# A change to a kernel

A Trainium2 kernel in raw Bass for eight cores. Each change is traced through the code before it is run; then its result is given, and at the end why.

## The inputs

From the reference program:

~~~python
D_MODEL = 1024
BATCH = 8
SEQ = 2048
DEPTH = 1
DEC_BATCH = 16
DEC_SEQ = 16
PAST_LEN = 4096
CHUNK = 64
WINDOW = 128
WIN_CHUNKS = WINDOW // CHUNK
N_HEADS = 16
N_KV_HEADS = 4
HEAD_DIM = 64
GROUP_REP = N_HEADS // N_KV_HEADS
ATTN_WIDTH = N_HEADS * HEAD_DIM
KV_WIDTH = N_KV_HEADS * HEAD_DIM
POOL_WINDOWS = (2, 4, 8, 16)
N_POOL_GROUPS = len(POOL_WINDOWS)
POOL_WIDTH = D_MODEL
POOL_GROUP = POOL_WIDTH // N_POOL_GROUPS
POOL_HIST = max(POOL_WINDOWS) - 1
N_BUCKETS = 32
MAX_DISTANCE = 128
EPS = 1e-6
NEG_INF = -1e30
SPLIT_SIZES = (ATTN_WIDTH, KV_WIDTH, KV_WIDTH, ATTN_WIDTH, POOL_WIDTH, POOL_WIDTH, D_MODEL, D_MODEL)
IN_WIDTH = sum(SPLIT_SIZES)
def setup_inputs(seed: int = 0) -> dict:
    key = jax.random.key(seed)
    ks = jax.random.split(key, 16)
    def nrm(k, shape, scale):
        return jax.random.normal(k, shape, jnp.float32) * scale
    return {
        "x_prompt": nrm(ks[0], (BATCH, SEQ, D_MODEL), 1.0),
        "x_sample": nrm(ks[1], (DEC_BATCH, DEC_SEQ, D_MODEL), 1.0),
        "state_attn_k": nrm(ks[2], (DEPTH, DEC_BATCH, WINDOW, N_KV_HEADS, HEAD_DIM), 1.0),
        "state_attn_v": nrm(ks[3], (DEPTH, DEC_BATCH, WINDOW, N_KV_HEADS, HEAD_DIM), 1.0),
        "state_pool": nrm(ks[4], (DEPTH, DEC_BATCH, POOL_HIST, POOL_WIDTH), 1.0),
        "norm_gain": 1.0 + nrm(ks[5], (DEPTH, D_MODEL), 0.1),
        "w_in": nrm(ks[6], (DEPTH, D_MODEL, IN_WIDTH), D_MODEL ** -0.5),
        "q_norm_gain": 1.0 + nrm(ks[7], (DEPTH, HEAD_DIM), 0.1),
        "k_norm_gain": 1.0 + nrm(ks[8], (DEPTH, HEAD_DIM), 0.1),
        "attn_sinks": nrm(ks[9], (DEPTH, N_HEADS), 1.0),
        "rel_bias": nrm(ks[10], (N_BUCKETS, N_HEADS), 0.5),
        "pool_w": nrm(ks[11], (DEPTH, N_POOL_GROUPS, POOL_GROUP, POOL_GROUP), POOL_GROUP ** -0.5),
        "pool_scale": 1.0 + nrm(ks[12], (DEPTH, POOL_WIDTH), 0.1),
        "w_attn_br": nrm(ks[13], (DEPTH, ATTN_WIDTH, D_MODEL), ATTN_WIDTH ** -0.5),
        "w_pool_br": nrm(ks[14], (DEPTH, POOL_WIDTH, D_MODEL), POOL_WIDTH ** -0.5),
        "w_out": nrm(ks[15], (DEPTH, D_MODEL, D_MODEL), D_MODEL ** -0.5),
    }
~~~

## The kernel

This version passes the check below. Parts that the changes do not touch are left out, as marked.

~~~python
from contextlib import ExitStack
import math
import numpy as np
import concourse.bass as bass
import concourse.mybir as mybir
from concourse.bass_utils import run_bass_kernel_spmd
F32 = mybir.dt.float32
BF16 = mybir.dt.bfloat16
ALU = mybir.AluOpType
AF = mybir.ActivationFunctionType
NCORES = 8
SEQ = 2048
D = 1024
NT = SEQ // 128
NTOK = SEQ + 32
NCH = 5
CH = NTOK // NCH
EPS = 1e-6
RING = 8
XS = 8
GORDER = (3, 2, 1, 0)
NG_GATES = 3
EARLY = 2
EARLY_TILES = (EARLY * CH + 127) // 128
NEW_TILES = [[t for t in range(NT + 1) if (c * CH + 127) // 128 <= t < (c * CH + CH + 127) // 128] for c in range(NCH)]
STORED = [(typ, i) for typ, n in (("k", 2), ("v", 2), ("q", 8), ("ag", 8), ("pu", 8), ("pg", 8), ("ma", 8), ("mp", 8),
                                  ("wa", 8), ("wp", 8), ("wo", 8), ("pw", 2)) for i in range(n)]
NBLK = len(STORED)
def cols(c):
    return slice(c * CH, (c + 1) * CH)
def tile_cols(t):
    return slice(t * 128, min((t + 1) * 128, NTOK))
class Banks:
    def __init__(self):
        self.n = [0] * 8
        self.i = 0
    def rot(self, lo, n):
        self.i += 1
        return self.use(lo + self.i % n)
    def use(self, b):
        self.n[b] += 1
        return (b, self.n[b])
def plan():
    bk = Banks()
    out = []
    def step(kind, *a, banks=(), blocks=()):
        out.append((kind, a, list(banks), list(blocks)))
    waiting = []
    nt = [0]
    def unit(typ, i, c):
        step("qa", typ, i, c, banks=[bk.rot(0, 5)], blocks=[(typ, i, 0)])
        flush()
        waiting.append((typ, i, c))
    def flush():
        while waiting:
            step("qb", *waiting.pop(), banks=[bk.use(5)])
    def turn():
        nt[0] += 1
        return bk.use(6 + nt[0] % 2)
    def xb(t):
        step("xb", t, banks=[turn()])
    def values(t):
        for sq in range(1 if t < NT else 2):
            step("v", t, sq, banks=[turn()], blocks=[("v", 0, 0), ("v", 1, 0)])
# ... lines 65 to 73 left out
        nxt = NEW_TILES[c + 1] if c + 1 < NCH else []
        old = NEW_TILES[c][3:] if c == 0 else NEW_TILES[c]
        for n, (typ, i) in enumerate([("k", 0), ("k", 1), ("q", 0), ("q", 1), ("q", 2), ("q", 3)]):
            unit(typ, i, c)
            for t in nxt[n:n + 1]:
                step("xa", t)
            for t in old[n:n + 1]:
                values(t)
            if n >= 2:
                for t in nxt[n - 2:n - 1]:
                    xb(t)
        if c == 0:
            step("setup", banks=[bk.use(5)])
    step("toeplitz")
    for i in range(4, 8):
        for c in range(NCH):
            unit("q", i, c)
    flush()
    def gate(typ, i, c):
        step("gate", typ, i, c, banks=[bk.rot(0, 8)], blocks=[(typ, i, 0)])
    for i in range(8):
        for c in range(NCH):
            gate("pg", i, c)
    def pool_parts(lo, n):
        its = [(lo + k, GORDER[(lo + k) // NCH], (lo + k) % NCH) for k in range(n)]
        for k in range(n + 2):
            if k < n:
                for j in range(2):
                    yield "pu", its[k] + (j,)
            if 0 < k <= n:
                yield "mix", its[k - 1]
            if k < n:
                yield "pre", its[k]
            if k > 1:
                yield "pool", its[k - 2]
    def pool_step(kind, a, banks):
        if kind == "pu":
            it, g, c, j = a
            step("pu", it, g, j, c, banks=[banks()], blocks=[("pu", 2 * g + j, 0)])
        elif kind == "pool":
            step("pool", *a, banks=[banks(), banks()])
        else:
            step(kind, *a)
        return kind in ("pu", "pool")
# ... lines 118 to 120 left out
    for kind, a in pool_parts(0, NG_GATES * NCH):
# ... lines 122 to 131 left out
    n_first = 2 * EARLY_TILES
    def dense_bank():
        return bk.rot(4, 4)
    def early_parts():
        for jb in range(8):
            for c in range(EARLY):
                for w in range(2):
                    yield "gm1", (jb, c, w)
            for c in range(EARLY):
                if c == 1:
                    yield "th", (jb,)
                for w in range(2):
                    if jb:
                        yield "br1", (jb - 1, c, w)
        for c in range(EARLY):
            for w in range(2):
                yield "br1", (7, c, w)
        for jb in range(8):
            for c in range(EARLY):
                yield "fin", (c, jb)
    def early_step(kind, a):
        if kind == "gm1":
            step("gm1", *a, banks=[dense_bank()], blocks=[(("ma", "mp")[a[2]], a[0], 0)])
        elif kind == "br1":
            step("br1", *a, banks=[dense_bank()], blocks=[(("wa", "wp")[a[2]], a[0], 0)])
        elif kind == "fin":
            step("fin", *a, banks=[dense_bank()], blocks=[("wo", a[1], 0)])
        else:
            step(kind, *a)
        return kind != "th"
    first = list(pool_parts(NG_GATES * NCH, (4 - NG_GATES) * NCH))
    later = list(early_parts())
    n_one, n_two = sum(k in ("pu", "pool") for k, a in first), sum(k != "th" for k, a in later)
    taken = [0]
    def fill(upto, parts, do):
        while parts and (taken[0] < upto or parts[0][0] == "th"):
            taken[0] += do(*parts.pop(0))
    pair = [(0, bk.n[0]), (1, bk.n[1])]
    def scores(item, kt):
        t = item[0]
        if t == 0 and kt == 0:
            return
        step("sc", *item, kt, banks=pair)
    def fill_at(x):
        if x <= 2 * n_first:
            fill(n_one * x / (2 * n_first), first, lambda k, a: pool_step(k, a, dense_bank))
        else:
            fill(n_one + (n_two - 4) * (x - 2 * n_first) / (2 * (len(items) - n_first)), later, early_step)
    scores(items[0], 0)
    scores(items[0], 1)
    for n, item in enumerate(items):
        if n == n_first:
            fill(n_one + 1, first, lambda k, a: pool_step(k, a, dense_bank))
            step("early")
            taken[0] = n_one
        if n + 1 < len(items):
            scores(items[n + 1], 0)
        fill_at(2 * n + 1)
        if n + 1 < len(items):
            scores(items[n + 1], 1)
        od = [bk.use(2), bk.use(3)]
        step("pv", *item, banks=od)
        step("norm", *item, banks=od)
        fill_at(2 * n + 2)
    fill(n_one + n_two + 1, later, early_step)
    step("residual")
    def merge(jb, c):
        step("gm", jb, c, banks=[bk.rot(0, 8), bk.rot(0, 8)], blocks=[("ma", jb, 1), ("mp", jb, 1)])
        step("br", jb, c, banks=[bk.rot(0, 8), bk.rot(0, 8)], blocks=[("wa", jb, 1), ("wp", jb, 1)])
    def final(c):
        for jb in range(8):
            step("fin", c, jb, banks=[bk.rot(0, 8)], blocks=[("wo", jb, 1)])
# ... lines 204 to 209 left out
def build_program():
    nc = bass.Bass("TRN2", target_bir_lowering=False, dynamic_dma_scratch_size=2048)
    def din(name, shape):
        return nc.dram_tensor(name, shape, F32, kind="ExternalInput").ap()
    def dout(name, shape):
        return nc.dram_tensor(name, shape, F32, kind="ExternalOutput").ap()
# ... lines 216 to 225 left out
    rb = din("rb", [32, 16])
# ... lines 227 to 235 left out
    scr = nc.dram_tensor("scr", [16, 128 * 384], F32, kind="Internal").ap()
    steps = plan()
    with ExitStack() as es:
        def sb(name, shape, dt):
            return es.enter_context(nc.sbuf_tensor(name, shape, dt))
        def sem(name):
            return es.enter_context(nc.semaphore(name))
        hT = sb("hT", [128, 8, NTOK], BF16)
        qm = sb("qm", [128, 8, NTOK], BF16)
# ... lines 245 to 253 left out
        xrx = sb("xrx", [128, 2, CH], F32)
        st = sb("st", [128, NT + 1, 4], F32)
        pout = sb("pout", [128, 8, 3, 15], F32)
        ident, bd_bf = cm[:, 0:128], cm[:, 128:256]
        qgcol, kgcol, psc8, sink_t, emask = pars[:, 0:1], pars[:, 1:2], pars[:, 10:18], pars[:, 18:34], pars[:, 34:37]
        mT = qm
        AT = 2080 + 2304 + 2048 + 256 + 256 + 256 + 2048 + 1024 + 1024
        PL = 832 + 3 * 928 + 2 * 928
        arena = sb("arena", [128, AT + PL], F32)
        off = [0]
        def carve(n_f32):
            o = off[0]
            off[0] += n_f32
            return arena[:, o:o + n_f32]
        kT = carve(2080).bitcast(BF16).rearrange("p (b n) -> p b n", b=2)
        vv = carve(2304).bitcast(BF16).rearrange("p (t c) -> p t c", t=18)
        E = carve(2048).bitcast(BF16).rearrange("p (a h q) -> p a h q", a=2, h=16)
        kTst = carve(256).bitcast(BF16).rearrange("p (s b k) -> p s b k", s=2, b=2)
        vst = carve(256).bitcast(BF16).rearrange("p (s c) -> p s c", s=2)
        hist = carve(256).rearrange("p (b s x) -> p b s x", b=8, s=2)
        pt = carve(2048).bitcast(BF16).rearrange("p (i f c) -> p i f c", i=4, f=2)
        praw = carve(1024).bitcast(BF16).rearrange("p (i f c) -> p i f c", i=2, f=2)
        dsb = carve(1024).rearrange("p (i c) -> p i c", i=2)
        mixed = carve(832).bitcast(BF16).rearrange("p (i j c) -> p i j c", i=2, j=2)
        U = carve(2784).rearrange("p (i j c) -> p i j c", i=3, j=2)
        A_, B_ = (carve(928).rearrange("p (j c) -> p j c", j=2) for _ in range(2))
        est = arena[:, AT - 4096:AT].rearrange("p (i c) -> p i c", i=4)
        th1 = arena[:, AT:AT + 1664].bitcast(BF16).rearrange("p (i w c) -> p i w c", i=2, w=4)
        tt = arena[:, AT + 1664:AT + 3328].rearrange("p (i w c) -> p i w c", i=2, w=2)
        z1 = arena[:, AT + 3328:AT + 4992].rearrange("p (w c) -> p w c", w=4)
        pwf = pw_sb[:, :, :].rearrange("p a c -> p (a c)").bitcast(F32)
        xr1 = [arena[:, AT + 4992:AT + 4992 + CH], pwf[:, 0:CH], pwf[:, CH:2 * CH], xrx[:, 0, :], xrx[:, 1, :]]
        xr = arena[:, 0:6 * 4 * CH].rearrange("p (i j c) -> p i j c", i=6, j=4)
        mo = 6 * 4 * CH
        th = arena[:, mo:mo + 2 * CH].bitcast(BF16).rearrange("p (i w c) -> p i w c", i=2, w=2)
        gpf = gp[:, :, :].rearrange("p b n -> p (b n)").bitcast(F32)
        gaf = ga[:, :, :].rearrange("p b n -> p (b n)").bitcast(F32)
        xbuf = gpf[:, 0:XS * 1024].rearrange("p (i c) -> p i c", i=XS)
        hp = gaf[:, 0:2048].bitcast(BF16).rearrange("p (i c) -> p i c", i=4)
        junk = gaf[:, 2048:2560].bitcast(BF16)
        gain_bc = gaf[:, 2560:3584]
        sqr = gaf[:, 3584:4416].bitcast(BF16).rearrange("p (i c) -> p i c", i=4)
        rst = gaf[:, 4416:4416 + 4 * CH].rearrange("p (i c) -> p i c", i=4)
# ... lines 297 to 305 left out
        psum = es.enter_context(nc.psum_tensor("psum", [128, 8 * 512], F32))
        pb = [psum[:, i * 512:(i + 1) * 512] for i in range(8)]
        pb01 = psum[:, 0:1024].rearrange("p (f c) -> p f c", f=2)
        filled = [sem("filled%d" % i) for i in range(8)]
        emptied = [sem("emptied%d" % i) for i in range(8)]
# ... lines 311 to 326 left out
        esink_done = sem("esink_done")
        stat = sem("stat")
        hp_done = sem("hp_done")
        sq_done = sem("sq_done")
        rs_done = sem("rs_done")
        kf_done = sem("kf_done")
        vo_done = sem("vo_done")
        kv_sent = sem("kv_sent")
        s_sent = sem("s_sent")
        toe = sem("toe")
        e_exp = sem("e_exp")
        e_done = sem("e_done")
        st_in = sem("st_in")
        hist_sem = sem("hist_sem")
        o_state = sem("o_state")
        sc_full = sem("sc_full")
        sc_gone = sem("sc_gone")
        pt_full = sem("pt_full")
        th_done = sem("th_done")
        ln_done = sem("ln_done")
        parts = sem("parts")
        rd_done = sem("rd_done")
        o_done = sem("o_done")
        ain = sem("ain")
        halo = sem("halo")
        sums = sem("sums")
        pu_mix = sem("pu_mix")
        po_done = sem("po_done")
        po_sent = sem("po_sent")
        mTd = sem("mTd")
        block = es.enter_context(nc.Block())
        at = {}
        for kind, a, banks, blocks in steps:
            at[(kind,) + a] = banks
        def full(key, i=-1):
            b, u = at[key][i]
            return filled[b], u
        def gone(key, i=-1):
            b, u = at[key][i]
            return emptied[b], u
        order, final_step = [], {}
        for si, (kind, a, banks, blocks) in enumerate(steps):
            for blk in blocks:
                if blk not in final_step:
                    order.append(blk)
                final_step[blk] = si
        number = {blk: i for i, blk in enumerate(order)}
        loads_at = {}
        for i in range(RING, len(order)):
            loads_at.setdefault(final_step[order[i - RING]] + 1, []).append(i)
        units = [a for kind, a, banks, blocks in steps if kind == "qb"]
        items = [a for kind, a, banks, blocks in steps if kind == "pv"]
        merges = [a[0:2] for kind, a, banks, blocks in steps if kind == "br" or (kind == "br1" and a[2] == 1)]
        early_fins = [a for kind, a, banks, blocks in steps if kind == "fin" and a[0] < EARLY]
        last_pool = [("pool",) + a for kind, a, banks, blocks in steps if kind == "pool"][-1]
        sums_at, n_sums = {}, 0
        for kind, a, banks, blocks in steps:
            if kind == "pre":
                n_sums += a[1] + (a[2] == 0)
                sums_at[a] = n_sums
        n_score, owner = {}, [None]
        for kind, a, banks, blocks in steps:
            if kind == "sc":
                n_score[a] = len(owner)
                owner.append(a[0:3])
        def ring_block(blk):
            return ring[:, number[blk] % RING, :].rearrange("p (k c) -> p k c", k=8)
        def item_shape(t, sq):
            return (t * 128, 128) if t < NT else (SEQ + 16 * sq, 16)
        def key_tile(t, sq, kb, kt, hf):
            h = slice(hf * 64, (hf + 1) * 64)
            g = slice((2 * kb + hf) * 64, (2 * kb + hf + 1) * 64)
            if t < NT:
                s = t - 1 + kt
                return kT[h, kb, s * 128:(s + 1) * 128], vv[:, s, g], 128
            if kt == 0:
                return kTst[h, sq, kb, :], vst[:, sq, g], 128
            return kT[h, kb, SEQ + 16 * sq:SEQ + 16 * sq + 16], vv[0:16, NT + sq, g], 16
        NX = NT + 1
        def x_load(e, t):
            n = 128 if t < NT else 32
            e.dma_start(out=xbuf[0:n, t % XS, :], in_=x[t * 128:t * 128 + n, :]).then_inc(x_in[t % XS], 16)
        def residual(e, n):
            c, jb = early_fins[n]
            e.dma_start(out=xr1[n % 5], in_=xT[2 * c + jb // 4, :, (jb % 4) * CH:(jb % 4 + 1) * CH]).then_inc(xr1_in[n % 5], 16)
        @block.sync
        def _(e):
# ... lines 414 to 416 left out
            for t in range(4, XS):
                x_load(e, t)
            e.dma_start(out=tb, in_=rb).then_inc(rb_in, 16)
            e.dma_start(out=G_sb, in_=cG).then_inc(rb_in, 16)
            e.dma_start(out=invc[:, :, :], in_=cINV.rearrange("p (a b) -> p a b", a=8)).then_inc(inv_in, 16)
            for kind, a, banks, blocks in steps:
# ... lines 423 to 427 left out
                elif kind == "toeplitz":
                    e.wait_ge(*gone(("setup",)))
                    e.dma_start(out=scr.rearrange("h (r i) -> h r i", i=384), in_=S_sb.unsqueeze(1).to_broadcast([16, 128, 384])).then_inc(s_sent, 16)
                    e.dma_start(out=hist, in_=hist_in).then_inc(hist_sem, 16)
# ... lines 432 to 434 left out
                                    in_=bass.AP(tensor=scr.tensor, offset=c0 + hh * 8 * 128 * 384, ap=[[383, 128], [128 * 384, 8], [1, 128]])).then_inc(toe, 16)
                    for bq in range(2):
                        e.dma_start(out=sko[bq], in_=skr[bq]).then_inc(o_state, 16)
                        e.dma_start(out=svo[bq], in_=sv[bq, 16:128, :]).then_inc(o_state, 16)
                    e.wait_ge(kf_done, 2)
                    e.dma_start(out=kn, in_=kf).then_inc(kv_sent, 16)
                    e.wait_ge(vo_done, 3)
                    e.dma_start(out=pv, in_=vo[:, 0, :]).then_inc(kv_sent, 16)
                    for bq in range(2):
                        e.dma_start(out=svn[bq], in_=vo[0:16, 1 + bq, :]).then_inc(kv_sent, 16)
                elif kind == "early":
                    e.wait_ge(pu_mix, 20)
                    e.wait_ge(halo, 20)
                    e.wait_ge(po_done, 8)
                    e.wait_ge(*full(last_pool))
                    e.dma_start(out=po, in_=pout[:, :, :, :]).then_inc(po_sent, 16)
                    for n in range(5):
                        residual(e, n)
                elif kind == "residual":
                    e.wait_ge(*full(("pv",) + items[-1]))
                    e.wait_ge(ain, len(items))
                elif kind == "br":
                    jb, c = a
                    if c == EARLY and jb < 6:
                        e.wait_ge(*gone(("br", jb, c)))
                        e.dma_start(out=xr[:, jb, :, :].rearrange("p j c -> p (j c)"), in_=xT[4 + jb]).then_inc(xr_in[jb], 16)
                elif kind == "fin":
                    c, jb = a
                    i = 2 * c + jb // 4
                    dst = yT[i, :, (jb % 4) * CH:(jb % 4 + 1) * CH]
                    e.wait_ge(*gone(("fin", c, jb)))
                    if c < EARLY:
                        n = early_fins.index(a)
# ... lines 468 to 473 left out
            for i in range(5):
                e.wait_ge(y1_sent[i], 16 * len(early_fins[i::5]))
            e.wait_ge(y_sent, 16 * 24)
            e.wait_ge(kv_sent, 16 * 4)
# ... lines 478 to 480 left out
        def _(e):
            def load(i):
                typ, j, _ = order[i]
                e.dma_start(out=ring[:, i % RING, :], in_=wts[STORED.index((typ, j))]).then_inc(w_in[i % RING], 16)
            e.dma_start(out=cm[:, :], in_=cM).then_inc(cm_in, 16)
            e.memset(ones_f, 1.0).then_inc(ones_done, 1)
# ... lines 487 to 493 left out
            for j in range(2):
                e.dma_start(out=pw_sb[:, j, :], in_=wts[STORED.index(("pw", j))]).then_inc(pw_in, 16)
            e.dma_start(out=kTst, in_=skT).then_inc(st_in, 16)
            e.dma_start(out=vst, in_=sv.rearrange("s t c -> t s c")).then_inc(st_in, 16)
            ns = 0
            n_m = 0
            for si, (kind, a, banks, blocks) in enumerate(steps):
# ... lines 501 to 504 left out
                if kind == "pre":
                    it, g, c = a
                    w, b0 = 2 << g, 2 * g
                    L = 432 if c < NCH - 1 else 464
# ... lines 509 to 538 left out
                    if c == 0:
                        F = A if g in (0, 2) else B
# ... lines 541 to 554 left out
        def _(e):
            n_q = n_n = n_m = 0
            e.dma_start(out=g_row, in_=ng).then_inc(gain_in, 16)
            for kind, a, banks, blocks in steps:
# ... lines 559 to 578 left out
                elif kind == "qa":
# ... lines 580 to 582 left out
                    if n_q > 4:
                        e.wait_ge(*full(("qb",) + units[n_q - 5]))
                    e.activation(out=sqr[:, n_q % 4, :], in_=pb[b][:, 0:CH], func=AF.Square).then_inc(sq_done, 1)
                elif kind == "qb":
                    b, u = banks[0]
                    i = units.index(a) + 1
                    e.wait_ge(filled[b], u)
                    if i > 4:
                        e.wait_ge(*gone(("qa",) + units[i - 5]))
                    e.activation(out=rst[:, i % 4, :], in_=pb[b][:, 0:CH], func=AF.Ln, bias=EPS).then_inc(emptied[b], 1)
                    e.wait_ge(emptied[b], u)
                    e.activation(out=rst[:, i % 4, :], in_=rst[:, i % 4, :], func=AF.Exp, scale=-0.5).then_inc(rs_done, 1)
                elif kind == "gate":
                    typ, i, c = a
                    b, u = banks[0]
                    e.wait_ge(filled[b], u)
                    if i == 0 and c == 0:
                        e.wait_ge(hp_done, NX)
                        e.wait_ge(*gone(("qa",) + units[-1]))
                        e.wait_ge(kv_sent, 16 * 4)
                        e.wait_ge(s_sent, 16)
                        e.wait_ge(parts, 7)
                    dst = (ga if typ == "ag" else gp)[:, i, cols(c)]
                    e.activation(out=dst, in_=pb[b][:, 0:CH], func=AF.Silu).then_inc(emptied[b], 1)
                elif kind == "bias":
                    for i, (ab, hh) in enumerate(((0, 0), (0, 1), (1, 0), (1, 1))):
                        e.wait_ge(toe, 16 * 4)
                        e.activation(out=E[:, ab, hh * 8:(hh + 1) * 8, :].rearrange("p h q -> p (h q)"), in_=est[:, i, :], func=AF.Exp).then_inc(e_exp, 1)
                elif kind == "sc":
                    t, sq, kb, kt = a
# ... lines 613 to 618 left out
                    elif n == 1:
                        e.wait_ge(e_exp, 4)
                    e.activation(out=praw[0:nk, n % 2, :, 0:4 * nq], in_=pb01[0:nk, :, 0:4 * nq], func=AF.Exp, scale=0.125).then_inc(sc_gone, 1)
                elif kind == "norm":
                    t, sq, kb = a
                    q0, nq = item_shape(t, sq)
                    b, u = banks[1]
                    n_n += 1
                    e.wait_ge(filled[b], u)
                    if n_n > 2:
                        e.wait_ge(ain, n_n - 2)
                    ds = dsb[:, n_n % 2, 0:4 * nq]
                    e.activation(out=ds, in_=pb[b][:, 0:4 * nq], func=AF.Ln).then_inc(emptied[b], 1)
                    e.wait_ge(emptied[b], u)
                    e.activation(out=ds, in_=ds, func=AF.Exp, scale=-1.0).then_inc(rd_done, 1)
                elif kind == "pu":
                    it, g, j, c = a
                    b, u = banks[0]
                    e.wait_ge(filled[b], u)
                    if it >= 3:
                        e.wait_ge(pu_mix, it - 2)
                        e.wait_ge(halo, it - 1)
                        e.wait_ge(po_done, 2 * ((it - 3 + 1) // NCH))
                    Uj = U[:, it % 3, j, :]
                    if c < NCH - 1:
                        e.activation(out=Uj[:, 16:16 + CH], in_=pb[b][:, 0:CH], func=AF.Copy).then_inc(emptied[b], 1)
                    else:
                        e.activation(out=Uj[:, 16:400], in_=pb[b][:, 0:384], func=AF.Copy)
                        e.activation(out=Uj[:, 400:464].rearrange("p (s x) -> p s x", s=2)[:, :, 16:32], in_=pb[b][:, 384:416].rearrange("p (s x) -> p s x", s=2), func=AF.Copy).then_inc(emptied[b], 1)
                elif kind == "th":
                    jb, = a
                    e.wait_ge(*gone(("gm1", jb, EARLY - 1, 1)))
                    e.activation(out=z1, in_=z1, func=AF.Ln, bias=1.0).then_inc(ln_done, 1)
                    if jb >= 2:
                        e.wait_ge(*gone(("br1", jb - 2, EARLY - 1, 1)))
                    e.wait_ge(ln_done, jb + 1)
                    e.activation(out=th1[:, jb % 2, :, :], in_=z1, func=AF.Exp, scale=-1.0).then_inc(th_done, 1)
                elif kind == "gm1":
                    jb, c, w = a
                    b, u = banks[0]
                    if jb == 0 and c == 0 and w == 0:
                        e.wait_ge(pu_mix, 20)
                        e.wait_ge(halo, 20)
                        e.wait_ge(po_done, 8)
                        e.wait_ge(*full(last_pool))
                    if jb:
                        e.wait_ge(th_done, jb)
                    e.wait_ge(filled[b], u)
                    e.activation(out=z1[:, 2 * c + w, :], in_=pb[b][:, 0:CH], func=AF.Exp, scale=-1.0).then_inc(emptied[b], 1)
                elif kind == "gm":
                    jb, c = a
                    if n_m == 0:
                        e.wait_ge(ain, len(items))
                    for w in range(2):
                        b, u = banks[w]
                        e.wait_ge(filled[b], u)
                        if n_m >= 2:
                            e.wait_ge(*gone(("br",) + merges[2 * 8 + n_m - 2], w))
                        e.activation(out=th[:, n_m % 2, w, :], in_=pb[b][:, 0:CH], func=AF.Tanh, scale=0.5).then_inc(emptied[b], 1)
                    n_m += 1
        @block.vector
        def _(e):
            n_n = n_m = n_vo = 0
            for kind, a, banks, blocks in steps:
# ... lines 683 to 707 left out
                elif kind == "qb":
# ... lines 709 to 715 left out
                    if typ == "k" and c == NCH - 1:
                        e.scalar_tensor_tensor(out=kf[:, i, :], in0=pb[b][:, 256:CH], scalar=gcol, in1=rst[:, n % 4, 256:CH], op0=ALU.mult, op1=ALU.mult).then_inc(kf_done, 1)
                    dst = kT[:, i, cols(c)] if typ == "k" else qm[:, i, cols(c)]
                    e.scalar_tensor_tensor(out=dst, in0=pb[b][:, 0:CH], scalar=gcol, in1=rst[:, n % 4, :], op0=ALU.mult, op1=ALU.mult).then_inc(emptied[b], 1)
                elif kind == "setup":
                    e.wait_ge(par_in, 16)
# ... lines 722 to 731 left out
                    e.wait_ge(parts, 5)
                    e.scalar_tensor_tensor(out=esink[:, 4, :], in0=eparts[:, 1, :], scalar=emask[:, 1:2], in1=esink[:, 3, :], op0=ALU.mult, op1=ALU.add).then_inc(parts, 1)
                    e.wait_ge(parts, 6)
                    e.scalar_tensor_tensor(out=esr[:, :, :, :].rearrange("p b f r -> p (b f r)"), in0=esink[:, 2, :], scalar=emask[:, 2:3], in1=esink[:, 4, :], op0=ALU.mult, op1=ALU.add).then_inc(parts, 1)
                elif kind == "bias":
                    e.wait_ge(e_exp, 4)
# ... lines 738 to 740 left out
                elif kind == "sc":
# ... lines 742 to 746 left out
                    if n > 4:
                        e.wait_ge(*full(("pv",) + owner[n - 4]))
                    e.tensor_tensor(out=pt[0:nk, n % 4, :, 0:4 * nq].rearrange("p f (r q) -> p f r q", r=4),
                                    in0=praw[0:nk, n % 2, :, 0:4 * nq].rearrange("p f (r q) -> p f r q", r=4),
                                    in1=E[0:nk, kt, kb * 8:(kb + 1) * 8, 0:nq].rearrange("p (f r) q -> p f r q", f=2), op=ALU.mult).then_inc(pt_full, 1)
                elif kind == "norm":
                    t, sq, kb = a
                    q0, nq = item_shape(t, sq)
                    b, u = banks[0]
                    n_n += 1
                    ds = dsb[:, n_n % 2, 0:4 * nq]
                    e.wait_ge(rd_done, n_n)
                    e.tensor_tensor(out=ds, in0=pb[b][:, 0:4 * nq], in1=ds, op=ALU.mult).then_inc(emptied[b], 1)
                    e.wait_ge(emptied[b], u)
                    if n_n == 1:
                        e.wait_ge(*gone(("gate", "ag", 7, NCH - 1)))
                    gs = ga[:, kb * 4:(kb + 1) * 4, q0:q0 + nq]
                    e.tensor_tensor(out=gs, in0=ds.rearrange("p (r q) -> p r q", r=4), in1=gs, op=ALU.mult).then_inc(ain, 1)
                elif kind == "pre":
                    it, g, c = a
                    L = 432 if c < NCH - 1 else 464
                    Ui = U[:, it % 3, :, :]
                    e.wait_ge(*gone(("pu", it, g, 0, c)))
                    e.wait_ge(*gone(("pu", it, g, 1, c)))
                    e.wait_ge(halo, it + 1)
                    if c == NCH - 1:
                        e.wait_ge(tail_in, it // NCH + 1)
                    if it:
                        e.wait_ge(pu_mix, it)
                    e.tensor_tensor(out=A_[:, :, 2:L], in0=Ui[:, :, 2:L], in1=Ui[:, :, 1:L - 1], op=ALU.add).then_inc(add1, 1)
                elif kind == "mix":
                    it, g, c = a
                    w = 2 << g
                    F = A_ if g in (0, 2) else B_
                    e.wait_ge(add1, it + 1)
                    e.wait_ge(sums, sums_at[a])
                    if it >= 2:
                        e.wait_ge(*full(("pool", it - 2, GORDER[(it - 2) // NCH], (it - 2) % NCH)))
                    n = CH if c < NCH - 1 else 384
                    ins = e.scalar_tensor_tensor(out=mixed[:, it % 2, :, 0:n], in0=F[:, :, 16:16 + n], scalar=1.0 / w, in1=U[:, it % 3, :, 16:16 + n], op0=ALU.mult, op1=ALU.subtract)
                    if c == NCH - 1:
                        for j in range(2):
                            ins = e.scalar_tensor_tensor(out=mixed[:, it % 2, j, 384:416].rearrange("p (s x) -> p s x", s=2),
                                                         in0=F[:, j, 400:464].rearrange("p (s x) -> p s x", s=2)[:, :, 16:32], scalar=1.0 / w,
                                                         in1=U[:, it % 3, j, 400:464].rearrange("p (s x) -> p s x", s=2)[:, :, 16:32], op0=ALU.mult, op1=ALU.subtract)
                    ins.then_inc(pu_mix, 1)
                elif kind == "pool":
                    it, g, c = a
                    for ob in range(2):
                        b, u = banks[ob]
                        blk = 2 * g + ob
                        e.wait_ge(filled[b], u)
                        gs = gp[:, blk, cols(c)]
                        e.scalar_tensor_tensor(out=gs, in0=pb[b][:, 0:CH], scalar=psc8[:, blk:blk + 1], in1=gs, op0=ALU.mult, op1=ALU.mult).then_inc(emptied[b], 1)
                elif kind == "br1":
                    jb, c, w = a
                    b, u = banks[0]
                    e.wait_ge(filled[b], u)
                    e.wait_ge(th_done, jb + 1)
                    if n_m >= 2:
                        e.wait_ge(mTd, n_m - 1)
                    e.tensor_tensor(out=tt[:, n_m % 2, w, :], in0=pb[b][:, 0:CH], in1=th1[:, jb % 2, 2 * c + w, :], op=ALU.mult).then_inc(emptied[b], 1)
                    n_m += w
                elif kind == "br":
                    jb, c = a
                    for w in range(2):
                        b, u = banks[w]
                        e.wait_ge(filled[b], u)
                        e.wait_ge(*gone(("gm", jb, c), w))
                        if n_m >= 2:
# ... lines 817 to 833 left out
        def _(e):
            ready = set()
            def weights(blocks):
                for blk in blocks:
                    if blk not in ready:
                        ready.add(blk)
                        e.wait_ge(w_in[number[blk] % RING], 16 * (number[blk] // RING + 1))
            def project(bank, blk, src, c):
                wb = ring_block(blk)
                b, u = bank
                if u > 1:
                    e.wait_ge(emptied[b], u - 1)
                for kc in range(8):
                    ins = e.matmul(pb[b][:, 0:CH], lhsT=wb[:, kc, :], rhs=src[:, kc, cols(c)], start=(kc == 0), stop=(kc == 7))
                ins.then_inc(filled[b], 1)
            n_q = 0
            for kind, a, banks, blocks in steps:
# ... lines 851 to 862 left out
                elif kind == "xb":
# ... lines 864 to 871 left out
                    for kc in range(8):
                        ins = e.transpose(out=pb[b][:, :].bitcast(BF16)[:, kc * 128:kc * 128 + n], in_=hp[0:n, t % 4, kc * 128:(kc + 1) * 128], identity=ident[0:n, 0:n])
                    ins.then_inc(filled[b], 1)
                elif kind == "qa":
                    typ, i, c = a
                    weights(blocks)
                    if typ == "k" and i == 0:
                        for t in NEW_TILES[c][-2:]:
                            e.wait_ge(*gone(("xb", t)))
                    project(banks[0], blocks[0], hT, c)
                elif kind == "qb":
# ... lines 883 to 885 left out
                    if u > 1:
                        e.wait_ge(emptied[b], u - 1)
                    e.matmul(pb[b][:, 0:CH], lhsT=bd_bf, rhs=sqr[:, n_q % 4, :], start=True, stop=True).then_inc(filled[b], 1)
                elif kind == "v":
                    t, sq = a
# ... lines 891 to 894 left out
                    if t < 3:
                        e.wait_ge(*gone(("xb", t)))
                    if u > 1:
                        e.wait_ge(emptied[b], u - 1)
                    for kc in range(8):
                        wv = ring[:, number[("v", kc // 4, 0)] % RING, (kc % 4) * 256:(kc % 4 + 1) * 256]
                        ins = e.matmul(pb[b][0:n, 0:256], lhsT=hT[:, kc, t0:t0 + n], rhs=wv, start=(kc == 0), stop=(kc == 7))
                    ins.then_inc(filled[b], 1)
                elif kind == "gate":
                    typ, i, c = a
                    weights(blocks)
                    project(banks[0], blocks[0], hT, c)
                elif kind == "sc":
                    t, sq, kb, kt = a
                    q0, nq = item_shape(t, sq)
                    if t == 0 and kb == 0:
                        e.wait_ge(*gone(("qa",) + units[-1]))
                        e.wait_ge(*gone(("v", NT, 1)))
                    if t == NT:
                        e.wait_ge(st_in, 32)
                    n = n_score[a]
                    if n == 1:
                        for b, u in banks:
                            e.wait_ge(emptied[b], u)
                    else:
                        e.wait_ge(sc_gone, n - 1)
                    for hf in range(2):
                        kk, v_, nk = key_tile(t, sq, kb, kt, hf)
                        ins = e.matmul(pb[hf][0:nk, 0:4 * nq].rearrange("p (r q) -> p r q", r=4), lhsT=kk,
                                       rhs=qm[hf * 64:(hf + 1) * 64, kb * 4:(kb + 1) * 4, q0:q0 + nq], start=True, stop=True)
                    ins.then_inc(sc_full, 1)
                elif kind == "pv":
                    t, sq, kb = a
                    q0, nq = item_shape(t, sq)
                    W = 4 * nq
                    (bo, uo), (bd, ud) = banks
# ... lines 931 to 939 left out
                    kts = [kt for kt in range(2) if a + (kt,) in n_score]
                    for kt in kts:
                        n = n_score[a + (kt,)]
                        e.wait_ge(pt_full, n)
                        first, last = kt == kts[0], kt == kts[-1]
                        nk = key_tile(t, sq, kb, kt, 0)[2]
                        for hf in range(2):
                            kk, v_, nk = key_tile(t, sq, kb, kt, hf)
                            ins = e.matmul(pb[bo][hf * 64:(hf + 1) * 64, 0:W], lhsT=v_, rhs=pt[0:nk, n % 4, hf, 0:W], start=first, stop=last)
                        if last:
                            ins.then_inc(filled[bo], 1)
                        for hf in range(2):
                            ins = e.matmul(pb[bd][hf * 64:(hf + 1) * 64, 0:W], lhsT=ones_bf[0:nk, :], rhs=pt[0:nk, n % 4, hf, 0:W], start=False, stop=last)
                        if last:
                            ins.then_inc(filled[bd], 1)
                elif kind == "pu":
                    it, g, j, c = a
                    weights(blocks)
                    project(banks[0], blocks[0], hT, c)
                elif kind == "pool":
                    it, g, c = a
                    if it == 0:
                        e.wait_ge(pw_in, 32)
                    e.wait_ge(pu_mix, it + 1)
                    wb = pw_sb[:, g // 2, :].rearrange("p (g k c) -> p g k c", g=2, k=2)
                    for ob in range(2):
                        b, u = banks[ob]
                        if u > 1:
                            e.wait_ge(emptied[b], u - 1)
                        for kc in range(2):
                            ins = e.matmul(pb[b][:, 0:CH], lhsT=wb[:, g % 2, kc, ob * 128:(ob + 1) * 128], rhs=mixed[:, it % 2, kc, :], start=(kc == 0), stop=(kc == 1))
                        ins.then_inc(filled[b], 1)
                elif kind == "gm1":
                    jb, c, w = a
                    weights(blocks)
                    project(banks[0], blocks[0], hT, c)
                elif kind == "br1":
                    jb, c, w = a
                    weights(blocks)
                    if jb == 0 and c == 0 and w == 0:
                        e.wait_ge(ain, 2 * EARLY_TILES)
                        e.wait_ge(*gone(last_pool))
                    project(banks[0], blocks[0], (ga, gp)[w], c)
                elif kind == "gm":
# ... lines 984 to 987 left out
                elif kind == "br":
                    jb, c = a
                    weights(blocks)
                    if jb == 0 and c == EARLY:
                        e.wait_ge(ain, len(items))
                    project(banks[0], blocks[0], ga, c)
                    project(banks[1], blocks[1], gp, c)
                elif kind == "fin":
                    c, jb = a
                    weights(blocks)
                    if jb == 0:
                        e.wait_ge(mTd, merges.index((7, c)) + 1)
                    project(banks[0], blocks[0], mT, c)
    return nc
def _bucket_onehot():
# ... lines 1003 to 1012 left out
    G = np.zeros((32, 384), np.float32)
    G[bucket, np.arange(384)] = 1.0
    return G
_CACHE = {}
C_Q, C_K, C_V, C_AG, C_PU, C_PG, C_MA, C_MP = 0, 1024, 1280, 1536, 2560, 3584, 4608, 5632
def _heads(j):
    kb, r = divmod(j, 4)
    return np.concatenate([np.arange(64) + 256 * (2 * kb + hf) + 64 * r for hf in range(2)])
def _lay_weights(win, wa, wp, wo, pw):
    def cut(w, cs):
        return w[:, cs].reshape(8, 128, 128).transpose(1, 0, 2).reshape(128, 1024)
# ... lines 1024 to 1045 left out
def kernel(x_prompt, x_sample, state_attn_k, state_attn_v, state_pool, norm_gain, w_in,
# ... lines 1047 to 1062 left out
    par[:, 0] = np.tile(f(q_norm_gain)[0], 2)
    par[:, 1] = np.tile(f(k_norm_gain)[0], 2)
# ... lines 1065 to 1107 left out
~~~

## The check

Each version is built for the chip and then run in the instruction-level simulator with its race detector on. The run must end, and the outputs must be finite and agree with the reference within bounds. A version can fail by a data race, a semaphore race, a deadlock, NaN or inf, wrong values, a read of memory that it has not written, or a refusal by the build. The simulator fills memory that was never written with NaN and refuses most reads of bytes that still belong to an earlier tile.

## Change 1, to the kernel above

~~~diff
--- before.py
+++ after.py
@@ -86,7 +86,7 @@
             step("setup", banks=[bk.use(5)])
     step("toeplitz")
     for i in range(4, 8):
-        for c in range(NCH):
+        for c in range(EARLY):
             unit("q", i, c)
     flush()
     def gate(typ, i, c):
@@ -159,9 +159,23 @@
         else:
             step(kind, *a)
         return kind != "th"
-    first = list(pool_parts(NG_GATES * NCH, (4 - NG_GATES) * NCH))
+    def query_parts():
+        its = [(i, c) for c in range(EARLY, NCH) for i in range(4, 8)]
+        for k in range(len(its) + 1):
+            if k < len(its):
+                yield "ra", its[k]
+            if k:
+                yield "rb", its[k - 1]
+    def first_step(kind, a):
+        if kind in ("ra", "rb"):
+            step(kind, *a, banks=[dense_bank()], blocks=[("q", a[0], 1)] if kind == "ra" else [])
+            return True
+        return pool_step(kind, a, dense_bank)
+    qs, ps = list(query_parts()), list(pool_parts(NG_GATES * NCH, (4 - NG_GATES) * NCH))
+    first = sorted([((k + 0.5) / len(qs), 0, p) for k, p in enumerate(qs)] + [((k + 0.5) / len(ps), 1, p) for k, p in enumerate(ps)], key=lambda e: e[0:2])
+    first = [p for _, _, p in first]
     later = list(early_parts())
-    n_one, n_two = sum(k in ("pu", "pool") for k, a in first), sum(k != "th" for k, a in later)
+    n_one, n_two = sum(k in ("pu", "pool", "ra", "rb") for k, a in first), sum(k != "th" for k, a in later)
     taken = [0]
     def fill(upto, parts, do):
         while parts and (taken[0] < upto or parts[0][0] == "th"):
@@ -174,14 +188,14 @@
         step("sc", *item, kt, banks=pair)
     def fill_at(x):
         if x <= 2 * n_first:
-            fill(n_one * x / (2 * n_first), first, lambda k, a: pool_step(k, a, dense_bank))
+            fill(n_one * x / (2 * n_first), first, first_step)
         else:
             fill(n_one + (n_two - 4) * (x - 2 * n_first) / (2 * (len(items) - n_first)), later, early_step)
     scores(items[0], 0)
     scores(items[0], 1)
     for n, item in enumerate(items):
         if n == n_first:
-            fill(n_one + 1, first, lambda k, a: pool_step(k, a, dense_bank))
+            fill(n_one + 1, first, first_step)
             step("early")
             taken[0] = n_one
         if n + 1 < len(items):
@@ -278,6 +292,7 @@
         U = carve(2784).rearrange("p (i j c) -> p i j c", i=3, j=2)
         A_, B_ = (carve(928).rearrange("p (j c) -> p j c", j=2) for _ in range(2))
         est = arena[:, AT - 4096:AT].rearrange("p (i c) -> p i c", i=4)
+        sq2 = B_.rearrange("p j c -> p (j c)")[:, 0:CH].bitcast(BF16).rearrange("p (i c) -> p i c", i=2)
         th1 = arena[:, AT:AT + 1664].bitcast(BF16).rearrange("p (i w c) -> p i w c", i=2, w=4)
         tt = arena[:, AT + 1664:AT + 3328].rearrange("p (i w c) -> p i w c", i=2, w=2)
         z1 = arena[:, AT + 3328:AT + 4992].rearrange("p (w c) -> p w c", w=4)
@@ -339,6 +354,8 @@
         st_in = sem("st_in")
         hist_sem = sem("hist_sem")
         o_state = sem("o_state")
+        sq2_done = sem("sq2_done")
+        rs2_done = sem("rs2_done")
         sc_full = sem("sc_full")
         sc_gone = sem("sc_gone")
         pt_full = sem("pt_full")
@@ -377,6 +394,7 @@
         units = [a for kind, a, banks, blocks in steps if kind == "qb"]
         items = [a for kind, a, banks, blocks in steps if kind == "pv"]
         merges = [a[0:2] for kind, a, banks, blocks in steps if kind == "br" or (kind == "br1" and a[2] == 1)]
+        later_q = [a for kind, a, banks, blocks in steps if kind == "ra"]
         early_fins = [a for kind, a, banks, blocks in steps if kind == "fin" and a[0] < EARLY]
         last_pool = [("pool",) + a for kind, a, banks, blocks in steps if kind == "pool"][-1]
         sums_at, n_sums = {}, 0
@@ -631,6 +649,24 @@
                     e.activation(out=ds, in_=pb[b][:, 0:4 * nq], func=AF.Ln).then_inc(emptied[b], 1)
                     e.wait_ge(emptied[b], u)
                     e.activation(out=ds, in_=ds, func=AF.Exp, scale=-1.0).then_inc(rd_done, 1)
+                elif kind == "ra":
+                    b, u = banks[0]
+                    n = later_q.index(a) + 1
+                    e.wait_ge(filled[b], u)
+                    if n == 1:
+                        e.wait_ge(pu_mix, NG_GATES * NCH)
+                    if n > 2:
+                        e.wait_ge(*full(("rb",) + later_q[n - 3]))
+                    e.activation(out=sq2[:, n % 2, :], in_=pb[b][:, 0:CH], func=AF.Square).then_inc(sq2_done, 1)
+                elif kind == "rb":
+                    b, u = banks[0]
+                    n = later_q.index(a) + 1
+                    e.wait_ge(filled[b], u)
+                    if n > 2:
+                        e.wait_ge(*gone(("ra",) + later_q[n - 3]))
+                    e.activation(out=xrx[:, n % 2, :], in_=pb[b][:, 0:CH], func=AF.Ln, bias=EPS).then_inc(emptied[b], 1)
+                    e.wait_ge(emptied[b], u)
+                    e.activation(out=xrx[:, n % 2, :], in_=xrx[:, n % 2, :], func=AF.Exp, scale=-0.5).then_inc(rs2_done, 1)
                 elif kind == "pu":
                     it, g, j, c = a
                     b, u = banks[0]
@@ -762,6 +798,12 @@
                         e.wait_ge(*gone(("gate", "ag", 7, NCH - 1)))
                     gs = ga[:, kb * 4:(kb + 1) * 4, q0:q0 + nq]
                     e.tensor_tensor(out=gs, in0=ds.rearrange("p (r q) -> p r q", r=4), in1=gs, op=ALU.mult).then_inc(ain, 1)
+                elif kind == "rb":
+                    i, c = a
+                    n = later_q.index(a) + 1
+                    b, u = at["ra", i, c][0]
+                    e.wait_ge(rs2_done, n)
+                    e.scalar_tensor_tensor(out=qm[:, i, cols(c)], in0=pb[b][:, 0:CH], scalar=qgcol, in1=xrx[:, n % 2, :], op0=ALU.mult, op1=ALU.mult).then_inc(emptied[b], 1)
                 elif kind == "pre":
                     it, g, c = a
                     L = 432 if c < NCH - 1 else 464
@@ -912,6 +954,10 @@
                         e.wait_ge(*gone(("v", NT, 1)))
                     if t == NT:
                         e.wait_ge(st_in, 32)
+                    if kb == 1:
+                        c = min(q0 + nq - 1, NTOK - 1) // CH
+                        if c >= EARLY:
+                            e.wait_ge(*gone(("ra", 7, c)))
                     n = n_score[a]
                     if n == 1:
                         for b, u in banks:
@@ -952,6 +998,17 @@
                             ins = e.matmul(pb[bd][hf * 64:(hf + 1) * 64, 0:W], lhsT=ones_bf[0:nk, :], rhs=pt[0:nk, n % 4, hf, 0:W], start=False, stop=last)
                         if last:
                             ins.then_inc(filled[bd], 1)
+                elif kind == "ra":
+                    i, c = a
+                    weights(blocks)
+                    project(banks[0], blocks[0], hT, c)
+                elif kind == "rb":
+                    b, u = banks[0]
+                    if u > 1:
+                        e.wait_ge(emptied[b], u - 1)
+                    n = later_q.index(a) + 1
+                    e.wait_ge(sq2_done, n)
+                    e.matmul(pb[b][:, 0:CH], lhsT=bd_bf, rhs=sq2[:, n % 2, :], start=True, stop=True).then_inc(filled[b], 1)
                 elif kind == "pu":
                     it, g, j, c = a
                     weights(blocks)
~~~

### Trace

1. The diff in order.
- `plan`: the early q loop shrinks from `range(NCH)` to `range(EARLY)`, so `qa`/`qb` for i = 4..7 cover only c = 0, 1.
- `query_parts`: 12 (i, c) pairs, c = 2..4 outer and i = 4..7 inner, as `ra`/`rb` steps. Each takes one `dense_bank()`. `ra` uses weight block ("q", i, 1).
- `first` becomes a sorted merge of `qs` and `ps`; `n_one` counts the new kinds; `fill` calls `first_step`.
- `sq2`: two bf16 slots laid over `B_`.
- New semaphores `sq2_done`, `rs2_done`; new list `later_q`.
- Scalar: `ra` squares into `sq2`; `rb` does Ln and Exp into `xrx`.
- Vector: `rb` writes `qm` from the `ra` bank and empties that bank.
- TensorE: `sc` gains a wait for kb = 1; `ra` projects; `rb` multiplies by `bd_bf`.

2. Is `sq2` free and of the right size? `B_` is 928 floats; 416 floats bitcast to 832 bf16, which is 2 x 416. The remaining pool group is GORDER[3] = 0, and `F = A_ if g in (0, 2) else B_` gives `A_` there. The last group on `B_` is g = 1, its = 10..14, and `e.wait_ge(pu_mix, NG_GATES * NCH)` waits for 15, which mix 14 raises after its wait on `sums`. What GpSimd does with `B_` for g = 0 lies partly in left-out lines. The printed `sums_at` adds g + (c == 0), so g = 0 has only a c = 0 operation, on `A`.

3. Does `z1` overwrite `sq2` too soon? `B_` starts at AT + 832 + 2784 + 928 = AT + 4544, so `sq2` covers 4544..4960, inside `z1` (3328..4992). The `gm1` activation follows every `rb` on Scalar, and each `rb` waits for `filled` of the matmul that read `sq2`. The `e.wait_ge(filled[b], u)` line of `rb` orders this.

4. Weights and scores. Four new blocks ("q", 4..7, 1) join `order` through the ordinary mechanism; `STORED.index((typ, j))` ignores the third field. For kb = 1, tile 6 covers queries 768..895, so c = 895 // 416 = 2, needing ("ra", 7, 2), the fourth `ra`. Tile 6 comes near the end of the first phase, so its plan position is after that `rb`.

5. The PSUM banks are the remaining large piece. A `ra` bank has an unusual lifetime: Scalar reads it for the square without an increment, and only Vector's `rb` releases it: `in0=pb[b][:, 0:CH], ..., in1=xrx[:, n % 2, :] ... .then_inc(emptied[b], 1)`. That instruction waits for `rs2_done` n, raised by Scalar's Exp, which follows `filled` of the `rb` matmul. So the `ra` bank cannot be emptied until TensorE has run the matching `rb`. In the older units, `qa` used `bk.rot(0, 5)` while `qb` used the separate bank 5; now both rotate through `bk.rot(4, 4)`, four banks shared with `pu` and `pool`. Can the rotation return to a held bank before its `rb`?

6. Merge by hand. `qs` has 24 entries: ra1, ra2, rb1, ra3, rb2, ra4, rb3, ... `ps` has 25: pu, pu, pre, pu, pu, mix, pre, pu, pu, mix, pre, pool, ... Keys are (k + 0.5)/24 and (k + 0.5)/25:
- 0.020 pu(15, j0), 0.0208 ra1, 0.060 pu(15, j1), 0.0625 ra2, 0.100 pre, 0.104 rb1, 0.140 pu(16, j0), 0.146 ra3, 0.180 pu(16, j1), 0.1875 rb2, 0.220 mix, 0.229 ra4, 0.260 pre, 0.271 rb3.
`fill` pops this list in order, so the TensorE stream keeps it. Score and pv steps placed between use banks 0..3 and never call `rot`.

7. Bank numbers, as offsets modulo 4 from the first of these uses:
- pu(15,0): 0; ra1: 1; pu(15,1): 2; ra2: 3; rb1: 0; pu(16,0): 1; ra3: 2; pu(16,1): 3; rb2: 0.
ra1 is released by rb1, which precedes pu(16,0) on offset 1, so that wait can be met. ra2 holds offset 3; pu(16,1) takes offset 3 next, while rb2 stands after it.

8. Follow that collision. Let ra2 be use u of its bank. pu(16,1) is use u + 1, and `project` executes `if u > 1: e.wait_ge(emptied[b], u - 1)`, so TensorE waits for `emptied[b] >= u`. Each use raises `emptied[b]` once, and use u is raised only by Vector's rb2. Could another increment stand in? Scalar's `pu` increments only after `filled` of its own use, which is this blocked matmul. Earlier uses total u - 1. None remains.
The chain is then: pu(16,1) on TensorE waits for Vector rb2; Vector rb2 waits for `rs2_done` 2; Scalar's rb2 waits for `filled` of rb2's bank; the rb2 matmul sits behind pu(16,1) in TensorE's own stream. The Trainium skill's TensorE page lets only LDWEIGHTS be pulled ahead, with MATMULs in program order, and a semaphore wait in the stream blocks what follows. The cycle is closed on every schedule.

9. A later trip confirms that it is no edge effect. The tail is ra12, mix, rb11, pool (two banks), rb12, pool (two banks): offsets s, s+1, s+2, s+3, s+4. rb12 itself lands on ra12's bank, and its own `emptied` wait would need its own result. Only runs with no `pu` or `pool` bank between `ra` and its `rb` would be safe, since ra, rb(n-1), ra(n+1), rb(n) already take all four.

10. Remaining places. `xrx[:, 0, :]` is reloaded by `residual` at `early`, which waits for `full(last_pool)` but not for Vector's read in rb12; that would be a possible race between the DMA and Vector. It is reached only after all of `first` has run, well beyond the stall. `in0` from PSUM with `in1` from SBUF and a [P, 1] scalar is legal on Vector, with one PSUM tensor input. The Scalar operands are ordinary, and the `sq2` matmul is bf16 by bf16. Nothing printed suggests a refused build.

11. Weighing. The step-8 cycle is met in the second pool iteration of the attention phase, before the `xrx` overlap can occur, and it depends on no timing. Earlier new accesses (`sq2`, first `xrx` writes) are ordered by `pu_mix` and `filled`. The forecast is that TensorE stops at pu(16, j1) waiting for the bank ra2 holds, and that the run ends as a deadlock.

Verdict before the run: it deadlocks (chance of passing: 3 in 100).

### Result

The version deadlocked.

~~~text
DeadlockException: Deadlock detected!
simulate(): machine quiescent with 5 timeline(s) still parked — deadlock:
  Core 0: ACT waits for PE, PE waits for ACT.
  Core 0: ACT is stuck at I-1501 (EventSemaphore, just after kernel.py:651): filled6 (Sem106) is 35 and must be >= 36. PE I-5612 (Matmult, kernel.py:889) would add 1, but comes 8 instructions after I-5604, where PE is stuck; 44 more instructions would add to it.
  Core 0: PE is stuck at I-5604 (EventSemaphore, just before kernel.py:889): emptied6 (Sem114) is 34 and must be >= 35. ACT I-1505 (Activation, kernel.py:680) would add 1, but comes 4 instructions after I-1501, where ACT is stuck; 45 more instructions would add to it.
  Core 0: PL is stuck at I-462 (EventSemaphore, just before kernel.py:542): emptied6 (Sem114) is 34 and must be >= 36. ACT I-1505 (Activation, kernel.py:680) would add 1, but comes 4 instructions after I-1501, where ACT is stuck; 45 more instructions would add to it.
  Core 0: DVE is stuck at I-2708 (EventSemaphore, just before kernel.py:806): rs2_done (Sem175) is 1 and must be >= 2. ACT I-1509 (Activation, kernel.py:669) would add 1, but comes 8 instructions after I-1501, where ACT is stuck; 10 more instructions would add to it.
  Core 0: SP is stuck at I-94 (EventSemaphore, just after kernel.py:462): pu_mix (Sem187) is 15 and must be >= 20. DVE I-2716 (TensorScalarPtr, kernel.py:828) would add 1, but comes 8 instructions after I-2708, where DVE is stuck; 4 more instructions would add to it.
~~~

## Trying a fix

Step 8 found it. PE is pu(16, j1), needing `emptied6` 35 from ra2, which DVE's rb2 owes; DVE waits for `rs2_done` 2, and ACT waits at the same `pu` for `filled6` 36. The line naming ACT I-1505 means `pu`'s later use. Step 10's `xrx` hazard is mended too.

~~~diff
--- before.py
+++ after.py
@@ -169,7 +169,8 @@
     def first_step(kind, a):
         if kind in ("ra", "rb"):
-            step(kind, *a, banks=[dense_bank()], blocks=[("q", a[0], 1)] if kind == "ra" else [])
+            bank = bk.use(4 + a[0] % 2) if kind == "ra" else bk.rot(6, 2)
+            step(kind, *a, banks=[bank], blocks=[("q", a[0], 1)] if kind == "ra" else [])
             return True
-        return pool_step(kind, a, dense_bank)
+        return pool_step(kind, a, lambda: bk.rot(6, 2))
     qs, ps = list(query_parts()), list(pool_parts(NG_GATES * NCH, (4 - NG_GATES) * NCH))
     first = sorted([((k + 0.5) / len(qs), 0, p) for k, p in enumerate(qs)] + [((k + 0.5) / len(ps), 1, p) for k, p in enumerate(ps)], key=lambda e: e[0:2])
@@ -467,4 +468,5 @@
                     e.wait_ge(*full(last_pool))
                     e.dma_start(out=po, in_=pout[:, :, :, :]).then_inc(po_sent, 16)
+                    e.wait_ge(*gone(("ra",) + later_q[-1]))
                     for n in range(5):
                         residual(e, n)
~~~

`ra` alternates banks 4 and 5; the order ra n, ra n+1, rb n, ra n+2 releases each before reuse. `pu`, `pool` and `rb` rotate over 6 and 7, whose earlier uses are emptied at their own steps. The added wait holds the `xrx` reloads until rb12 has read. The risk lies in left-out lines, chiefly weight reloads and GpSimd's use of `B_`, never reached past the stall. A pass is likely. Chance of passing: 87 in 100.

The patched version passed the check.

The pass confirms the new bank order and finds no race on `xrx` with the added wait; no run left that wait out, so its need is not proven. Every wait of `ra`, `rb`, `pu` and `pool` for a free bank now looks back to a release at an earlier step, which cures the fault. The patched version was not run on a chip. In that phase `pu`, `pool` and `rb` now share two banks, not four. The query work stays in the attention phase.

## Why change 1 failed

The deciding rule, from the code, is that where the release of a bank needs a later matmul, that matmul must stand before the reuse of the bank in TensorE's stream, because TensorE takes the steps in order and its wait for the bank holds all that follows. Before the change, a `qa` bank was also released only by its `qb`, after the next `qa`; but `qa` rotated over five banks while `qb` used bank 5, so that `qb` always stood before the reuse. Each `dense_bank()` use was released at its own step. A chip would hang too, because these are real semaphore waits and MATMULs keep program order.

The trace in hindsight. Step 8 decided it, with the bank count of step 7.

Step 9 is false in "Only runs with no `pu` or `pool` bank between `ra` and its `rb` would be safe": pu(15,1) lies between ra1 and rb1, which take offsets 1 and 0, and that is safe. Its tail count for ra12 and rb12 is right.

Step 10 named only `xrx[:, 0, :]`. `residual` also refills `xrx[:, 1, :]`, which rb11 reads, but there the plan already gives an order: the last `pool` reuses a bank that DVE empties in the `pool` before it, which follows rb11 on DVE. The possible race over `xrx[:, 0, :]` was not reached in the failing run. In the patched version, the wait on `gone(("ra",) + later_q[-1])` orders rb12's read before the loads.

Step 2 rested partly on left-out GpSimd lines.

To carry over. When a step's PSUM bank is released only by a later step, and the bank is in a rotation with other uses, write out the merged issue order with bank numbers. Check that no reuse of the bank stands in TensorE's stream before a matmul that the release needs.
